# A change to a kernel

A Trainium2 kernel in Tile. Each change is traced through the code before it is run; then its result is given, and at the end why.

## The inputs

From the reference program:

~~~python
D_MODEL = 1024
BATCH = 1
SEQ = 1024
DEPTH = 2
MEM_LEN = 256
BRANCH_WIDTH = D_MODEL // 2
N_BRANCH = 3
DA_QK_DIM = 64
DA_V_DIM = 2 * DA_QK_DIM
DA_WIDTH = BRANCH_WIDTH
DA_HEADS = DA_WIDTH // DA_V_DIM
DA_QK_WIDTH = 2 * DA_HEADS * DA_QK_DIM
RW_HEAD = 64
RW_WIDTH = BRANCH_WIDTH
RW_HEADS = RW_WIDTH // RW_HEAD
RW_DECAY_LORA = 64
RW_AAA_LORA = 64
RW_SHIFT_WIDTH = 3 * RW_WIDTH + RW_DECAY_LORA + RW_AAA_LORA
MU_SPLITS = (RW_WIDTH, 2 * RW_WIDTH, 3 * RW_WIDTH, 3 * RW_WIDTH + RW_DECAY_LORA)
CA_HEADS = 4
CA_WIDTH = BRANCH_WIDTH
CA_HEAD_DIM = CA_WIDTH // CA_HEADS
ROPE_THETA = 500000.0
ROPE_FRAC = 4
Q_BLOCK = 128
NORM_EPS = 1e-6
GN_EPS = 64e-5
IN_SIZES = (
    DA_QK_WIDTH, DA_QK_WIDTH, DA_WIDTH, DA_WIDTH,
    RW_WIDTH, RW_WIDTH, RW_WIDTH, RW_DECAY_LORA, RW_AAA_LORA,
    RW_WIDTH,
    CA_WIDTH, CA_WIDTH,
    N_BRANCH * D_MODEL,
)
IN_WIDTH = sum(IN_SIZES)
IN_SPLITS = tuple(sum(IN_SIZES[:i + 1]) for i in range(len(IN_SIZES) - 1))
def setup_inputs(seed: int = 0) -> dict:
    key = jax.random.key(seed)
    ks = jax.random.split(key, 24)
    L = DEPTH
    n = lambda k, shape, s: s * jax.random.normal(k, shape, jnp.float32)
    return {
        'x': n(ks[0], (BATCH, SEQ, D_MODEL), 1.0),
        'mem': n(ks[1], (BATCH, MEM_LEN, D_MODEL), 1.0),
        'norm_g': 1.0 + n(ks[2], (L, D_MODEL), 0.05),
        'mem_norm_g': 1.0 + n(ks[3], (L, D_MODEL), 0.05),
        'w_in': n(ks[4], (L, D_MODEL, IN_WIDTH), D_MODEL ** -0.5),
        'w_mem_kv': n(ks[5], (L, D_MODEL, 2 * CA_WIDTH), D_MODEL ** -0.5),
        'da_q_norm': 1.0 + n(ks[6], (L, DA_QK_DIM), 0.05),
        'da_k_norm': 1.0 + n(ks[7], (L, DA_QK_DIM), 0.05),
        'da_lambda': n(ks[8], (L, 4, DA_QK_DIM), 0.1),
        'da_subln': 1.0 + n(ks[9], (L, DA_V_DIM), 0.05),
        'rw_mu': jax.random.uniform(ks[10], (L, RW_SHIFT_WIDTH), jnp.float32),
        'rw_w0': -3.0 + n(ks[11], (L, RW_WIDTH), 1.0),
        'rw_w_up': n(ks[12], (L, RW_DECAY_LORA, RW_WIDTH), 0.1),
        'rw_a0': n(ks[13], (L, RW_WIDTH), 0.1),
        'rw_a_up': n(ks[14], (L, RW_AAA_LORA, RW_WIDTH), RW_AAA_LORA ** -0.5),
        'rw_k_k': 0.85 + n(ks[15], (L, RW_WIDTH), 0.05),
        'rw_k_a': 1.0 + n(ks[16], (L, RW_WIDTH), 0.05),
        'rw_r_k': n(ks[17], (L, RW_HEADS, RW_HEAD), 0.1),
        'rw_ln_g': 1.0 + n(ks[18], (L, RW_WIDTH), 0.05),
        'rw_ln_b': n(ks[19], (L, RW_WIDTH), 0.02),
        'ca_q_norm': 1.0 + n(ks[20], (L, CA_HEAD_DIM), 0.05),
        'ca_k_norm': 1.0 + n(ks[21], (L, CA_HEAD_DIM), 0.05),
        'w_branch': n(ks[22], (L, N_BRANCH, BRANCH_WIDTH, D_MODEL), BRANCH_WIDTH ** -0.5),
        'w_out': n(ks[23], (L, D_MODEL, D_MODEL), D_MODEL ** -0.5),
    }
def setup_inputs(seed=0):
    import zlib
    import numpy as np
    out = dict(_drawn_inputs(seed))
    spreads = {}
    factors = {'mem_norm_g': 8.0,
     'da_q_norm': 3.146,
     'da_k_norm': 3.028,
     'da_lambda': 3.619,
     'da_subln': 3.262,
     'rw_a0': 3.156,
     'rw_k_k': 3.698,
     'rw_ln_b': 6.058,
     'ca_q_norm': 8.0,
     'ca_k_norm': 8.0}
    for name, (base, spread) in spreads.items():
        noise = np.random.default_rng([zlib.crc32(name.encode()), seed]).standard_normal(out[name].shape)
        drawn = base * np.exp(spread * noise) if base else spread * noise
        out[name] = __import__('jax').numpy.asarray(drawn.astype(out[name].dtype))
    for name, factor in factors.items():
        out[name] = (out[name] * factor).astype(out[name].dtype)
    return out
~~~

## The kernel

This version passes the check below. Parts that the changes do not touch are left out, as marked.

~~~python
import math
from contextlib import ExitStack
import numpy as np
import concourse.bass as bass
import concourse.tile as tile
from concourse import mybir
from concourse._compat import with_exitstack
F32 = mybir.dt.float32
F32R = mybir.dt.float32r
BF16 = mybir.dt.bfloat16
I32 = mybir.dt.int32
AF = mybir.ActivationFunctionType
ALU = mybir.AluOpType
AX = mybir.AxisListType
P = 128
S = 1024
D = 1024
DEPTH = 2
NK = D // P
M = 256
NT = S // P
C = 64
EPS = 1e-6
GN_EPS = 64e-5
EH = math.exp(-0.5)
NEG = -1e30
# ... lines 27 to 30 left out
_sizes = dict(g=8, mg=8, mu=13, w0=4, a0=4, kk=4, ka=4, rk=4, lg=4, lb=4,
              caq=1, cak=1, daq=1, dak=1, sub=1)
PC, _o = {}, 0
for _k, _n in _sizes.items():
    PC[_k] = (_o, _o + _n)
    _o += _n
NPAR = _o
# ... lines 38 to 40 left out
    CC[_k] = (_o, _o + _n)
    _o += _n
NCON = _o
def constants():
    c = np.zeros((P, NCON), np.float32)
    def part(name):
        return c[:, CC[name][0]:CC[name][1]]
# ... lines 48 to 64 stand in the diff
    ang = (np.arange(S, dtype=np.float32)[None, :] * inv[:, None]).astype(np.float32).astype(np.float64)
# ... lines 66 to 72 stand in the diff
    f = {k: np.asarray(v) for k, v in inp.items()}
    def tiles(w):
        k, c = w.shape[1:]
        return np.ascontiguousarray(w.reshape(L, k // P, P, c // P, P).transpose(0, 3, 2, 1, 4))
    def col(a, n):
        return a.reshape(L, n, P).transpose(0, 2, 1)
    def twice(a):
        return np.concatenate([a, a], axis=1)[:, :, None]
    lam = np.broadcast_to(f["da_lambda"].reshape(L, 1, 256), (L, P, 256))
    par = np.concatenate([
# ... lines 83 to 85 left out
        twice(f["da_q_norm"]), twice(f["da_k_norm"]), f["da_subln"][:, :, None]], axis=2)
    con, att = constants()
    wb = f["w_branch"].reshape(L, 3, 4, P, 4, 256).transpose(0, 1, 4, 3, 2, 5)
    return {
        "xT": np.ascontiguousarray(f["x"][0].T.reshape(NK, P, S)),
        "memT": np.ascontiguousarray(f["mem"][0].T.reshape(NK, P, M).transpose(1, 0, 2)),
        "par": np.ascontiguousarray(par),
        "lam": np.ascontiguousarray(lam),
        "lora": np.ascontiguousarray(np.concatenate([f["rw_w_up"], f["rw_a_up"]], axis=1)),
        "w_in": tiles(f["w_in"]),
        "w_mem": tiles(f["w_mem_kv"]),
        "w_branch": np.ascontiguousarray(wb),
        "w_out": tiles(f["w_out"]),
        "con": con,
        "att": att,
    }
@with_exitstack
def trunk(ctx, tc, io, out, layers=DEPTH, dump=None):
    nc = tc.nc
    PSUM, DRAM = bass.MemoryType.PSUM, bass.MemoryType.DRAM
    cp = ctx.enter_context(tc.tile_pool(name="cp", bufs=1))
    lp = ctx.enter_context(tc.tile_pool(name="lp", bufs=1))
    hp = ctx.enter_context(tc.tile_pool(name="hp", bufs=1))
    wp = ctx.enter_context(tc.tile_pool(name="wp", bufs=2))
    tp = ctx.enter_context(tc.tile_pool(name="tp", bufs=3))
    dp = ctx.enter_context(tc.tile_pool(name="dp", bufs=1, space=DRAM))
    pj = ctx.enter_context(tc.tile_pool(name="pj", bufs=2, space=PSUM))
    pa = ctx.enter_context(tc.tile_pool(name="pa", bufs=2, space=PSUM))
    pu = ctx.enter_context(tc.tile_pool(name="pu", bufs=1, space=PSUM))
    pg = ctx.enter_context(tc.tile_pool(name="pg", bufs=3, space=PSUM))
    con = cp.tile([P, NCON], F32, name="con")
    nc.sync.dma_start(con, io["con"])
    par = cp.tile([P, DEPTH, NPAR], F32, name="par")
# ... lines 119 to 122 left out
    ones = cp.tile([P, 1], F32, name="ones")
    nc.vector.memset(ones, 1.0)
    neh = cp.tile([P, 1], F32, name="neh")
    nc.vector.memset(neh, -0.5 * EH)
    def ttv(o, a, b, op, eng=None):
        (eng or nc.vector).tensor_tensor(o, a, b, op=op)
    def stt(o, a, s, b, op0, op1):
        nc.vector.scalar_tensor_tensor(o, a, s, b, op0=op0, op1=op1)
    def split(hi, lo, src, eng=None):
        nc.scalar.activation(hi, src, AF.Copy)
        ttv(lo, src, hi.bitcast(F32), ALU.subtract, eng)
    def rsqrt(o, ms, n, scale, eps, post=1.0, tag="rs"):
        v = tp.tile([P, 16], F32, name="rs_v", tag=tag + "_v")[:, :n]
        t = tp.tile([P, 16], F32, name="rs_t", tag=tag + "_t")[:, :n]
        i = tp.tile([P, 16], I32, name="rs_i", tag=tag + "_i")[:, :n]
        nc.vector.tensor_scalar(v, ms, scale, eps, op0=ALU.mult, op1=ALU.add)
        nc.vector.tensor_scalar(i, v.bitcast(I32), 1, None, op0=ALU.arith_shift_right)
        nc.vector.tensor_scalar(i, i, -1, 0x5F3759DF, op0=ALU.mult, op1=ALU.add)
        y = i.bitcast(F32)
        for k in range(3):
            ttv(t, y, y, ALU.mult)
            stt(t, t, -0.5, v, ALU.mult, ALU.mult)
            if k < 2:
                stt(y, t, 1.5, y, ALU.add, ALU.mult)
            else:
                stt(o, t, 1.5, y, ALU.add, ALU.mult)
        if post != 1.0:
            nc.vector.tensor_scalar(o, o, post, None, op0=ALU.mult)
    def weight(src, eng=None, wp=wp):
        raw = wp.tile([P, 8 * P], F32, name="w_raw", tag="w_raw")
        hi = wp.tile([P, 8 * P], F32R, name="w_hi", tag="w_hi")
        lo = wp.tile([P, 8 * P], F32R, name="w_lo", tag="w_lo")
        nc.sync.dma_start(raw, src.rearrange("p k c -> p (k c)"))
        with tc.high_priority():
            split(hi, lo, raw, eng or nc.gpsimd)
        return (hi.rearrange("p (k c) -> p k c", k=src.shape[1]),
                lo.rearrange("p (k c) -> p k c", k=src.shape[1]))
    def product(ps, w, act, nk, cols, toks):
# ... lines 161 to 167 stand in the diff
        return slice(h * 512, h * 512 + 512)
    def project(h, l, j, take, eng=None):
        w = weight(io["w_in"][l, j], eng)
        for hf in range(2):
            ps = pj.tile([P, 512], F32, name="ps_pj", tag="pj")
            product(ps, w, h, NK, slice(0, P), half(hf))
            with tc.high_priority():
                take(hf, ps)
    def transpose(o, i):
        nc.tensor.transpose(o, i, ident)
    def token_sums(ps, sq, n, rhs, first=True, last=True):
        c = rhs.shape[-1]
        for j in range(n):
            nc.tensor.matmul(ps[:, j * c:(j + 1) * c], sq[:, j * P:(j + 1) * P], rhs,
                             start=first and j == 0, stop=last, skip_group_check=True)
    def spread(ps, col, n, c):
        b = tp.tile([P, 512], F32, name="spread", tag="t512")
        bv = b[:, :n * P].rearrange("p (j c f) -> p j c f", j=n, c=c)
        nc.scalar.copy(bv, col.rearrange("p (j c) -> p j c", c=c).unsqueeze(3).to_broadcast([P, n, c, P // c]))
        for j in range(n):
            nc.tensor.matmul(ps[:, j * P:(j + 1) * P], b[:, j * P:(j + 1) * P], ident,
                             start=j == 0, stop=True, skip_group_check=True)
    def pcol(l, name, i=0):
# ... lines 191 to 196 stand in the diff
        rsqrt(r, ss[:, :4], 4, 1.0 / D, EPS)
        rb = pg.tile([P, 512], F32, name="ps_rb", tag="g")
        spread(rb, r, 4, 1)
        rbs = tp.tile([P, 512], F32, name="rbs", tag="t512")
        nc.scalar.copy(rbs, rb)
        for k in range(NK):
            t = tp.tile([P, 512], F32, name="h_t", tag="t512")
            stt(t, x1[:, k, :], pcol(l, "g", k), rbs, ALU.mult, ALU.mult)
            split(hh[:, k, half(hf)], hl[:, k, half(hf)], t, nc.gpsimd if k % 3 == 2 else nc.vector)
    def squares(ss, x, k):
        sq = tp.tile([P, 512], F32, name="sq", tag="t512")
        nc.scalar.activation(sq, x, AF.Square)
        token_sums(ss, sq, 4, ones, first=k == 0, last=k == NK - 1)
    def prepare(l):
        q = {}
        q["lora"] = lp.tile([P, 512], F32, name="lora", tag="lora")
        nc.sync.dma_start(q["lora"], io["lora"][l])
        m = lp.tile([P, 13 + 8 + 8 + 4 + 8 + 8], F32, name="misc", tag="misc")
        o = 0
        def take(n):
            nonlocal o
            o += n
            return m[:, o - n:o]
        def pc(name):
            return par[:, l, PC[name][0]:PC[name][1]]
        q["omu"] = take(13)
        nc.vector.tensor_scalar(q["omu"], pc("mu"), -1.0, 1.0, op0=ALU.mult, op1=ALU.add)
        q["hw0"], q["ha0"] = take(4), take(4)
        nc.vector.tensor_scalar(q["hw0"], pc("w0"), 0.5, None, op0=ALU.mult)
        nc.vector.tensor_scalar(q["ha0"], pc("a0"), 0.5, None, op0=ALU.mult)
        q["hka"], q["oka"] = take(4), take(4)
        nc.vector.tensor_scalar(q["hka"], pc("ka"), 0.5, None, op0=ALU.mult)
# ... lines 229 to 236 stand in the diff
        e2, nlam = take(2), take(1)
        lt = tp.tile([P, 512], F32, name="lam", tag="t512")
        nc.sync.dma_start(lt[:, :256], io["lam"][l])
        lv = lt[:, :256].rearrange("p (a b d) -> p a b d", a=2, b=2)
        pr = lt[:, 256:384].rearrange("p (a d) -> p a d", a=2)
        ttv(pr, lv[:, :, 0, :], lv[:, :, 1, :], ALU.mult)
        nc.vector.tensor_reduce(e2, pr, axis=AX.X, op=ALU.add)
        nc.scalar.activation(e2, e2, AF.Exp)
# ... lines 245 to 292 stand in the diff
            nc.scalar.activation(th, ps, AF.Tanh, scale=0.5)
            stt(th, th, 1.0, ps, ALU.add, ALU.mult)
            nc.gpsimd.dma_start(z_d[n, i][:, half(hf)], th)
        project(h, l, j, take)
    def shifted(l, q, mp, mi, hf, ps, carry, o):
        m = mp.tile([P, 513], F32, name="sh_m", bufs=2)
        if hf == 0:
            nc.gpsimd.memset(m[:, 0:1], 0.0)
        else:
            nc.scalar.copy(m[:, 0:1], carry)
        nc.scalar.activation(m[:, 1:513], ps, AF.Identity, scale=pcol(l, "mu", mi))
        if hf == 0:
            nc.scalar.copy(carry, m[:, 512:513])
        stt(o, ps, q["omu"][:, mi:mi + 1], m[:, 0:512], ALU.mult, ALU.add)
    def lora_inputs(l, q, h, mp):
        lw = mp.tile([P, S], F32, name="lw", bufs=1)
        carry = mp.tile([P, 1], F32, name="carry", bufs=4)
        def take(hf, ps):
            shifted(l, q, mp, 12, hf, ps, carry, lw[:, half(hf)])
            nc.scalar.activation(lw[0:64, half(hf)], lw[0:64, half(hf)], AF.Tanh)
        project(h, l, T_LORA, take)
        return lw
    def rwkv_prepare(l, q, h, ch, mp, lw, p):
# ... lines 316 to 318 left out
        for n, t in (("k", T_RWK), ("v", T_RWV), ("r", T_RWR)):
            x[n] = mp.tile([P, S], F32, name=f"sh_{n}", bufs=1)
            carry = mp.tile([P, 1], F32, name="carry", bufs=4)
            project(h, l, t + p, lambda hf, ps: shifted(l, q, mp, "rkv".index(n) * 4 + p, hf, ps, carry,
                                                        x[n][:, half(hf)]))
        for hf in range(2):
            r, k, v = (x[n][:, half(hf)] for n in "rkv")
            cols = slice(p * P, p * P + P)
            pw = pg.tile([P, 512], F32, name="ps_lo", tag="g")
            nc.tensor.matmul(pw, q["lora"][0:64, cols], lw[0:64, half(hf)], start=True, stop=True)
# ... lines 329 to 348 left out
            sq = mp.tile([P, 512], F32, name="r_sq", bufs=1)
            nc.scalar.activation(sq, k, AF.Square, scale=pcol(l, "kk", p))
            ss = pg.tile([P, 512], F32, name="ps_ss", tag="g")
# ... lines 352 to 355 left out
            rb = pg.tile([P, 512], F32, name="ps_rb", tag="g")
# ... lines 357 to 373 left out
            for c4 in range(2):
                for hd in range(2):
                    rows = slice(hd * 64, hd * 64 + 64)
# ... lines 377 to 395 left out
            nc.scalar.copy(vv[0:64, 0], pv[0:64])
            nc.scalar.copy(vv[0:64, 1], pv[64:128])
        return sc, ra, kn, vu, bv, dc
    def rwkv_run(l, q, mp, p, sc, ra, kn, vu, bv, dc):
        scv = sc.rearrange("p c h t -> p t (c h)")
        lt_t = mp.tile([P, 1024], F32, name="inv_l", bufs=1)
        xt = mp.tile([P, 1024], F32, name="inv_x", bufs=1)
        ut = mp.tile([P, 512], F32, name="inv_u", bufs=1)
# ... lines 404 to 411 left out
        for kx in range(31):
            n, w = 31 - kx, kx // 2 + 1
            u = ut[:, :n * w].rearrange("p (a b) -> p a b", b=w)
            ttv(u, lt[:, kx + 1:, kx:kx + 1].to_broadcast([P, n, w]),
                xe[:, kx:kx + 1, :w].to_broadcast([P, n, w]), ALU.mult)
            ttv(xe[:, kx + 1:, :w], xe[:, kx + 1:, :w], u, ALU.add)
# ... lines 418 to 421 left out
        hs = lt_t[96:128].rearrange("p (n j) -> p n j", j=32)
        ph = [pa.tile([P, 512], F32, name="ps_h", tag="a") for _ in range(2)]
# ... lines 424 to 427 left out
        for b in range(2):
            nc.scalar.copy(lt_t[96:128, half(b)], ph[b][96:128, :])
        nc.vector.transpose(scv[64:96, 64:96, :], xt[0:32])
        nc.vector.transpose(scv[96:128, 96:128, :], xt[32:64])
        ph = [pa.tile([P, 512], F32, name="ps_h", tag="a") for _ in range(2)]
        for n in range(32):
            nc.tensor.matmul(ph[n // 16][64:96, (n % 16) * 32:(n % 16) * 32 + 32], hs[:, n, :], scn[96:128, n, 96:128],
# ... lines 435 to 441 stand in the diff
        st = None
        for c in range(16):
            hf, ci = c // 8, c % 8
            v, r = vu[hf], ra[hf]
            a = pa.tile([P, 512], F32, name="ps_a", tag="a")
            for hd in range(2):
                hc = slice(hd * 64, hd * 64 + 64)
                nc.tensor.matmul(a[:, hc], sc[0:64, c, hd, :], v[0:64, ci, hc], start=hd == 0, stop=False,
                                 skip_group_check=True)
            if st is not None:
                nc.tensor.matmul(a[:, :P], r[:, ci, :], st, start=False, stop=False, skip_group_check=True)
            z = mp.tile([P, P], F32, name="cz", bufs=2)
            nc.vector.tensor_copy(z[64:128, :], a[64:128, :P])
            u = pu.tile([P, 512], F32, name="ps_u", tag="u")
            for hd in range(2):
                hc = slice(hd * 64, hd * 64 + 64)
                nc.tensor.matmul(u[64:128, hc], sc[64:128, c, hd, 64:128], z[64:128, hc], start=hd == 0, stop=True,
                                 skip_group_check=True)
            nc.vector.tensor_copy(v[64:128, ci, :], u[64:128, :P])
            if c < 15:
                for hd in range(2):
                    hc = slice(hd * 64, hd * 64 + 64)
                    nc.tensor.matmul(u[hc, P:P + 64], kn[hf][:, ci, hc], v[:, ci, hc], start=hd == 0, stop=True,
                                     skip_group_check=True)
                s2 = sts[c % 2]
                dcc = dc[hf][:, ci:ci + 1]
                if st is not None:
                    sd = mp.tile([P, P], F32, name="sd", bufs=1)
                    nc.vector.tensor_scalar(sd, st, dcc, None, op0=ALU.mult)
                for hd in range(2):
                    hc = slice(hd * 64, hd * 64 + 64)
                    if st is None:
                        nc.vector.tensor_scalar(s2[hc, hc], u[hc, P:P + 64], dcc[hc], None, op0=ALU.mult)
                    else:
                        stt(s2[hc, hc], u[hc, P:P + 64], dcc[hc], sd[hc, hc], ALU.mult, ALU.add)
                st = s2
            for hd in range(2):
                hc = slice(hd * 64, hd * 64 + 64)
                nc.tensor.matmul(a[0:64, hc], sc[64:128, c, hd, 0:64], v[64:128, ci, hc], start=False, stop=True,
# ... lines 481 to 493 stand in the diff
        nc.sync.dma_start(zs, z_d[1, p])
        for hf in range(2):
# ... lines 496 to 502 stand in the diff
            nc.gpsimd.dma_start(y_d[1, p][:, half(hf)], y)
    def cross_prepare(l, q, h, mp, i):
        qT = mp.tile([P, S], F32, name="cq", bufs=2)
        ss = pu.tile([P, 512], F32, name="ps_ss", tag="u")
        def take(hf, ps):
            sq = tp.tile([P, 512], F32, name="sq", tag="t512")
            nc.scalar.copy(qT[:, half(hf)], ps)
            nc.scalar.activation(sq, ps, AF.Square)
            token_sums(ss[:, hf * 4:], sq, 4, ones, first=hf == 0)
        project(h, l, T_CAQ + i, take)
        es = mp.tile([P, NT], F32, name="ces", bufs=2)
        rsqrt(es, ss[:, :NT], NT, 1.0 / P, EPS, post=P ** -0.5)
        return qT, es
    def cross_run(mp, kT, vm, i, qT, es):
        zs = mp.tile([P, S], F32, name="zs", bufs=1)
        nc.sync.dma_start(zs, z_d[2, i])
        pT = [mp.tile([P, S], F32, name="dwT", bufs=2) for _ in range(2)]
        for t2 in range(4):
            ps = pg.tile([P, 512], F32, name="ps_c", tag="g")
            for u in range(2):
                t = t2 * 2 + u
                nc.tensor.matmul(ps[:, u * M:u * M + M], qT[:, t * P:t * P + P], kT[:, i, :], start=True, stop=True)
# ... lines 525 to 527 left out
            nc.vector.tensor_reduce(mx, pv, axis=AX.X, op=ALU.max)
            stt(mx, mx, -1.0, es[:, t2 * 2:t2 * 2 + 2], ALU.mult, ALU.mult)
            e = mp.tile([P, 2, M], F32, name="ce", bufs=2)
            for u in range(2):
                t = t2 * 2 + u
                nc.scalar.activation(e[:, u, :], pv[:, u, :], AF.Exp, scale=es[:, t:t + 1], bias=mx[:, u:u + 1],
# ... lines 534 to 536 left out
                nc.vector.tensor_scalar(e[:, u, :], e[:, u, :], ls[:, u:u + 1], None, op0=ALU.mult)
            pt = pa.tile([P, 512], F32, name="ps_t", tag="a")
            for u in range(2):
                for m in range(2):
                    transpose(pt[:, (m * 2 + u) * P:(m * 2 + u + 1) * P], e[:, u, m * P:m * P + P])
            for m in range(2):
                nc.vector.tensor_copy(pT[m][:, t2 * 256:t2 * 256 + 256], pt[:, m * 256:m * 256 + 256])
        for hf in range(2):
# ... lines 545 to 559 stand in the diff
                nc.scalar.activation(g[:, half(hf)], ps, AF.Identity, scale=pcol(l, "da" + n))
                nc.scalar.activation(sq, ps, AF.Square)
                token_sums(ss[:, hf * 8:], sq, 4, hind, first=hf == 0)
            project(h, l, tl + i, take)
            if n == "q":
                rsqrt(es.rearrange("p t c -> p (t c)"), ss[:, :16], 16, 1.0 / 64, EPS, post=0.125)
            else:
                r = mp.tile([P, 16], F32, name="dkr", bufs=2)
                rsqrt(r, ss[:, :16], 16, 1.0 / 64, EPS)
                for hf in range(2):
# ... lines 570 to 584 stand in the diff
            nc.scalar.copy(vt, ps)
            pt = pu.tile([P, 512], F32, name="ps_t", tag="u")
            for j in range(4):
                transpose(pt[:, j * P:j * P + P], vt[:, j * P:j * P + P])
# ... lines 589 to 598 stand in the diff
            nk = (t + 1) * P
# ... lines 600 to 606 stand in the diff
                for b in range(nb):
# ... lines 608 to 615 stand in the diff
                    pss.append((ps, n))
# ... lines 617 to 623 stand in the diff
                if nb == 2:
                    ttv(ls[:, 0:1], ls[:, 0:1], ls[:, 1:2], ALU.add)
                ee.append(e)
                ll.append(ls)
            cf = mp.tile([P, 2], F32, name="dcf", bufs=2)
            nc.vector.reciprocal(cf[:, 0:1], ll[0][:, 0:1])
            nc.vector.reciprocal(cf[:, 1:2], ll[1][:, 0:1])
            stt(cf[:, 1:2], cf[:, 1:2], ll[0][:, 0:1], q["nlam"], ALU.mult, ALU.mult)
            stt(ee[0][:, :nk], ee[1][:, :nk], cf[:, 1:2], ee[0][:, :nk], ALU.mult, ALU.add)
            wT = mp.tile([P, NT, P], F32, name="dwT", bufs=2)
            for b in range(nb):
                n = min(4, t + 1 - b * 4)
                pt = pa.tile([P, 512], F32, name="ps_t", tag="a")
                for j in range(n):
                    transpose(pt[:, j * P:j * P + P], ee[0][:, (b * 4 + j) * P:(b * 4 + j + 1) * P])
                dst = wT[:, b * 4:b * 4 + n, :].rearrange("p t k -> p (t k)")
                if b == 0:
                    nc.scalar.copy(dst, pt[:, :n * P])
                else:
                    nc.vector.tensor_copy(dst, pt[:, :n * P])
            po = pa.tile([P, 512], F32, name="ps_o", tag="a")
            for j in range(t + 1):
                nc.tensor.matmul(po[:, :P], wT[:, j, :], v[:, j, :], start=j == 0, stop=j == t)
# ... lines 647 to 659 stand in the diff
        for ni, n in enumerate((1, 2, 0)):
            yh = [mp.tile([P, S], F32R, name="yh", bufs=4) for _ in range(4)]
            yl = [mp.tile([P, S], F32R, name="yl", bufs=4) for _ in range(4)]
            for i in range(4):
                yr = mp.tile([P, S], F32, name="yr", bufs=2)
                nc.sync.dma_start(yr, y_d[n, i])
                split(yh[i], yl[i], yr, nc.vector)
            for dd in range(4):
                wb = weight(io["w_branch"][l, n, dd], wp=mp)
                for d2 in range(2):
                    d = dd * 2 + d2
                    wg = weight(io["w_in"][l, T_GATE + n * 8 + d])
                    for hf in range(2):
                        ps = pj.tile([P, 512], F32, name="ps_pj", tag="pj")
                        product(ps, wg, h, NK, slice(0, P), half(hf))
                        tg = tp.tile([P, 512], F32, name="tg", tag="t512")
                        nc.scalar.activation(tg, ps, AF.Tanh, scale=0.5)
                        pb = pg.tile([P, 512], F32, name="ps_b", tag="g")
                        k3 = 0
                        for i in range(4):
                            for a, b in ((0, yh), (0, yl), (1, yh)):
                                nc.tensor.matmul(pb, wb[a][:, i, d2 * P:d2 * P + P], b[i][:, half(hf)],
                                                 start=k3 == 0, stop=k3 == 11)
                                k3 += 1
                        if ni == 0:
                            stt(mg[:, d, half(hf)], tg, 1.0, pb, ALU.add, ALU.mult)
                        else:
                            stt(tg, tg, 1.0, pb, ALU.add, ALU.mult)
# ... lines 688 to 698 stand in the diff
                w = weight(io["w_out"][l, d])
# ... lines 700 to 716 stand in the diff
            for k in range(NK):
# ... lines 718 to 723 stand in the diff
            with tc.tile_pool(name="rwp", bufs=1) as mp:
                lw = lora_inputs(l, q, h, mp)
                for p in range(4):
                    unit = rwkv_prepare(l, q, h, ch, mp, lw, p)
                    silu(h, l, T_RWZ + p, 1, p)
                    if p < 3:
                        rwkv_run(l, q, ch, p, *unit)
                        silu(h, l, T_CAZ + p, 2, p)
                        silu(h, l, T_DAZ + p, 0, p)
            rwkv_run(l, q, ch, 3, *unit)
# ... lines 734 to 740 stand in the diff
                        ahead = cross_prepare(l, q, h, mp, i + 1) if i < 3 else None
# ... lines 742 to 758 stand in the diff
            with tc.tile_pool(name="mep", bufs=1) as mp:
                merge(l, h, mp, mg)
            if dump is not None and l == layers - 1:
                dump(nc, y_d=y_d, z_d=z_d, mg=mg)
            hn = new_h() if l < layers - 1 else None
            with tc.tile_pool(name="oup", bufs=1) as mp:
                project_out(l, mp, mg, hn)
            h = hn
def kernel(**inputs):
# ... lines 768 to 770 left out
    arrays, io = {}, {}
    for name, a in layout(inputs).items():
        arrays[f"in_{name}_dram"] = a
        io[name] = nc.dram_tensor(f"in_{name}_dram", a.shape, F32, kind="ExternalInput").ap()
    out = nc.dram_tensor("out_0_dram", (NK, P, S), F32, kind="ExternalOutput").ap()
    with tile.TileContext(nc) as tc:
        trunk(tc, io, out)
    r = _run(nc, [arrays], core_ids=[0])
    return np.ascontiguousarray(r.results[0]["out_0_dram"].reshape(D, S).T)[None]
~~~

## The check

Each version is built for the chip and then run in the instruction-level simulator with its race detector on. The run must end, and the outputs must be finite and agree with the reference within bounds. A version can fail by a data race, a semaphore race, a deadlock, NaN or inf, wrong values, a read of memory that it has not written, or a refusal by the build. The simulator fills memory that was never written with NaN and refuses most reads of bytes that still belong to an earlier tile. Tile gives a tile its slot at its first write; tiles of one tag take their slots in the order in which the code first writes them, while other ready work may be reordered; a deadlock over slots is found when the kernel is built.

## Change 1, to the kernel above

~~~diff
--- before.py
+++ after.py
@@ -48,17 +48,12 @@
     part("ident")[:] = np.eye(P)
     blk = np.arange(P) // 64
     part("bones")[:] = blk[:, None] == blk[None, :]
-    att = np.zeros((P, 2 * S + 2 * P), np.float32)
-    perm = att[:, 2 * S:2 * S + P]
-    for b in (0, 64):
-        for d in range(8):
-            perm[b + d + 8, b + d] = -1.0
-            perm[b + d, b + d + 8] = 1.0
+    att = np.zeros((P, 2 * S + P), np.float32)
     s = np.arange(64)[:, None]
     t = np.arange(64)[None, :]
     m = np.concatenate([s <= t, s < t], axis=1)
     part("mask")[:] = np.concatenate([m, m], axis=0)
-    att[:, 2 * S + P:] = np.where(np.arange(P)[:, None] >= np.arange(P)[None, :], 0.0, NEG)
+    att[:, 2 * S:] = np.where(np.arange(P)[:, None] >= np.arange(P)[None, :], 0.0, NEG)
     part("hind")[:] = blk[:, None] == np.arange(2)[None, :]
     part("one").reshape(P, 8, 65)[:, :, 0] = 1.0
     inv = (np.float32(1.0) / (np.float32(500000.0) ** (np.arange(0, 16, 2, dtype=np.float32) / np.float32(16)))).astype(np.float32)
@@ -66,7 +61,7 @@
     att[:, :S] = 1.0
     for b in (0, 8, 64, 72):
         att[b:b + 8, :S] = np.cos(ang)
-        att[b:b + 8, S:2 * S] = np.sin(ang)
+        att[b:b + 8, S:2 * S] = np.sin(ang) if b % 64 else -np.sin(ang)
     return c, att
 def layout(inp):
     L = DEPTH
@@ -161,7 +156,7 @@
         n = 0
         for k in range(nk):
             for a, b in ((0, 0), (0, 1), (1, 0)):
-                nc.tensor.matmul(ps, w[a][:, k, cols], act[b][:, k, toks],
+                nc.tensor.matmul(ps, w[a][:, k, cols], act[b][k] if toks is None else act[b][:, k, toks],
                                  start=n == 0, stop=n == 3 * nk - 1)
                 n += 1
     def half(h):
@@ -191,6 +186,7 @@
         return par[:, l, PC[name][0] + i:PC[name][0] + i + 1]
     y_d = dp.tile([3, 4, P, S], F32, name="y_d")
     z_d = dp.tile([3, 4, P, S], F32, name="z_d")
+    kv_d = dp.tile([DEPTH, 8, P, M], F32, name="kv_d")
     x_d = dp.tile([NK, P, S], F32, name="x_d")
     def normed(l, hf, x1, ss, hh, hl):
         r = tp.tile([P, 4], F32, name="h_r", tag="h_r")
@@ -229,8 +225,6 @@
         nc.vector.tensor_scalar(q["oka"], pc("ka"), -0.5, 1.0, op0=ALU.mult, op1=ALU.add)
         q["nkk"] = take(4)
         nc.vector.tensor_scalar(q["nkk"], pc("kk"), -1.0, None, op0=ALU.mult)
-        q["gqk"] = take(1)
-        ttv(q["gqk"], pc("caq"), pc("cak"), ALU.mult)
         lam_init = 0.8 - 0.6 * math.exp(-0.3 * l)
         q["sub"] = take(1)
         nc.vector.tensor_scalar(q["sub"], pc("sub"), 1.0 - lam_init, None, op0=ALU.mult)
@@ -245,48 +239,50 @@
         stt(nlam, e2[:, 1:2], -lam_init, e2[:, 0:1], ALU.add, ALU.subtract)
         q["nlam"] = nlam
         return q
-    def memory(l, q, ap):
-        kT = ap.tile([P, 4, M], F32, name="kT", bufs=1)
-        vm = ap.tile([P, 4, 2, P], F32, name="vm", bufs=1)
-        with tc.tile_pool(name="mp", bufs=1) as mp:
-            mt = mp.tile([P, NK, M], F32, name="mt")
-            nc.sync.dma_start(mt, io["memT"])
-            ss = pg.tile([P, 512], F32, name="ps_ss", tag="g")
+    def memory(mp, gqk):
+        mt = mp.tile([P, NK, M], F32, name="mt")
+        nc.sync.dma_start(mt, io["memT"])
+        ss = pg.tile([P, 512], F32, name="ps_ss", tag="g")
+        for k in range(NK):
+            sq = tp.tile([P, 512], F32, name="sq", tag="t512")[:, :M]
+            nc.scalar.activation(sq, mt[:, k, :], AF.Square)
+            token_sums(ss, sq, 2, ones, first=k == 0, last=k == NK - 1)
+        r = tp.tile([P, 2], F32, name="m_r", tag="m_r")
+        rsqrt(r, ss[:, :2], 2, 1.0 / D, EPS)
+        rb = pg.tile([P, 512], F32, name="ps_rb", tag="g")
+        spread(rb, r, 2, 1)
+        rbs = mp.tile([P, M], F32, name="m_rb")
+        nc.scalar.copy(rbs, rb[:, :M])
+        for l in range(layers):
+            mh = mp.tile([P, NK, M], F32R, name="mh", bufs=2)
+            ml = mp.tile([P, NK, M], F32R, name="ml", bufs=2)
             for k in range(NK):
-                sq = tp.tile([P, 512], F32, name="sq", tag="t512")[:, :M]
-                nc.scalar.activation(sq, mt[:, k, :], AF.Square)
-                token_sums(ss, sq, 2, ones, first=k == 0, last=k == NK - 1)
-            r = tp.tile([P, 2], F32, name="m_r", tag="m_r")
-            rsqrt(r, ss[:, :2], 2, 1.0 / D, EPS)
-            rb = pg.tile([P, 512], F32, name="ps_rb", tag="g")
-            spread(rb, r, 2, 1)
-            mh = mp.tile([P, NK, M], F32R, name="mh")
-            ml = mp.tile([P, NK, M], F32R, name="ml")
-            for k in range(NK):
-                stt(mt[:, k, :], mt[:, k, :], pcol(l, "mg", k), rb[:, :M], ALU.mult, ALU.mult)
-                split(mh[:, k, :], ml[:, k, :], mt[:, k, :])
+                t = mp.tile([P, M], F32, name="m_t", bufs=2)
+                stt(t, mt[:, k, :], pcol(l, "mg", k), rbs, ALU.mult, ALU.mult)
+                split(mh[:, k, :], ml[:, k, :], t)
             for j in range(8):
                 w = weight(io["w_mem"][l, j])
                 ps = pj.tile([P, 512], F32, name="ps_pj", tag="pj")[:, :M]
                 product(ps, w, (mh, ml), NK, slice(0, P), slice(0, M))
-                kv = mp.tile([P, M], F32, name="kv", bufs=1)
+                kv = mp.tile([P, M], F32, name="kv", bufs=2)
                 nc.scalar.copy(kv, ps)
+                o = mp.tile([P, M], F32, name="kvo", bufs=2)
                 if j < 4:
-                    s2 = mp.tile([P, M], F32, name="ks", bufs=1)
+                    s2 = mp.tile([P, M], F32, name="ks", bufs=2)
                     nc.scalar.activation(s2, ps, AF.Square)
-                    ss = pg.tile([P, 512], F32, name="ps_ss", tag="g")
+                    ss = pa.tile([P, 512], F32, name="ps_ss", tag="a")
                     token_sums(ss, s2, 2, ones)
-                    r = tp.tile([P, 2], F32, name="m_r", tag="m_r")
-                    rsqrt(r, ss[:, :2], 2, 1.0 / P, EPS)
-                    rb = pg.tile([P, 512], F32, name="ps_rb", tag="g")
+                    r = mp.tile([P, 2], F32, name="k_r", bufs=2)
+                    rsqrt(r, ss[:, :2], 2, 1.0 / P, EPS, tag="kr")
+                    rb = pa.tile([P, 512], F32, name="ps_rb", tag="a")
                     spread(rb, r, 2, 1)
-                    stt(kT[:, j, :], kv, q["gqk"], rb[:, :M], ALU.mult, ALU.mult)
+                    stt(o, kv, gqk[:, l:l + 1], rb[:, :M], ALU.mult, ALU.mult)
                 else:
-                    pt = pg.tile([P, 512], F32, name="ps_t", tag="g")
+                    pt = pu.tile([P, 512], F32, name="ps_t", tag="u")
                     for t in range(2):
                         transpose(pt[:, t * P:(t + 1) * P], kv[:, t * P:(t + 1) * P])
-                    nc.vector.tensor_copy(vm[:, j - 4, :, :], pt[:, :M].rearrange("p (t d) -> p t d", t=2))
-        return kT, vm
+                    nc.vector.tensor_copy(o, pt[:, :M])
+                nc.gpsimd.dma_start(kv_d[l, j], o)
     def silu(h, l, j, n, i):
         def take(hf, ps):
             th = tp.tile([P, 512], F32, name="z_t", tag="t512")
@@ -435,7 +431,7 @@
                              start=True, stop=True)
         for b in range(2):
             nc.vector.tensor_copy(scn[64:96, b * 16:b * 16 + 16, 96:128], ph[b][64:96, :].rearrange("p (n t) -> p n t", t=32))
-        yn = mp.tile([P, 8, P], F32, name="yn", bufs=1)
+        yn = mp.tile([P, 8, P], F32, name="inv_x", bufs=1)
         sts = [mp.tile([P, P], F32, name="st", bufs=2) for _ in range(2)]
         for s2 in sts:
             nc.gpsimd.memset(s2, 0.0)
@@ -481,13 +477,14 @@
                                  skip_group_check=True)
             nc.scalar.copy(yn[(c % 2) * 64:(c % 2) * 64 + 64, c // 2, :], a[0:64, :P])
         yv = yn.rearrange("p t (h f) -> p (t h) f", h=2)
-        t1 = mp.tile([P, 1024], F32, name="inv_x", bufs=1)
         mean = mp.tile([P, 16], F32, name="gn_m", bufs=1)
         nc.vector.tensor_reduce(mean, yv, axis=AX.X, op=ALU.add)
         nc.vector.tensor_scalar(mean, mean, 1.0 / 64, None, op0=ALU.mult)
         ttv(yv, yv, mean.unsqueeze(2).to_broadcast([P, 16, 64]), ALU.subtract)
-        nc.scalar.activation(t1, yn.rearrange("p t f -> p (t f)"), AF.Square)
-        nc.vector.tensor_reduce(mean, t1.rearrange("p (n f) -> p n f", f=64), axis=AX.X, op=ALU.add)
+        for hf in range(2):
+            t1 = mp.tile([P, 512], F32, name="inv_u", bufs=1)
+            nc.scalar.activation(t1, yn[:, hf * 4:hf * 4 + 4, :].rearrange("p t f -> p (t f)"), AF.Square)
+            nc.vector.tensor_reduce(mean[:, hf * 8:hf * 8 + 8], t1.rearrange("p (n f) -> p n f", f=64), axis=AX.X, op=ALU.add)
         rsqrt(mean, mean, 16, 1.0 / 64, GN_EPS, tag="gn")
         ttv(yv, yv, mean.unsqueeze(2).to_broadcast([P, 16, 64]), ALU.mult)
         zs = mp.tile([P, S], F32, name="inv_l", bufs=1)
@@ -496,7 +493,7 @@
             ps = pa.tile([P, 512], F32, name="ps_y", tag="a")
             for j in range(4):
                 transpose(ps[:, j * P:(j + 1) * P], yn[:, hf * 4 + j, :])
-            y = mp.tile([P, 512], F32, name="y_o", bufs=1)
+            y = mp.tile([P, 512], F32, name="y_o", bufs=2)
             nc.scalar.activation(y, ps, AF.Identity, scale=pcol(l, "lg", p), bias=pcol(l, "lb", p))
             ttv(y, y, bv[hf], ALU.add, nc.gpsimd)
             ttv(y, y, zs[:, half(hf)], ALU.mult, nc.gpsimd)
@@ -545,15 +542,15 @@
             ps = pg.tile([P, 512], F32, name="ps_o", tag="g")
             for m in range(2):
                 nc.tensor.matmul(ps, vm[:, i, m, :], pT[m][:, half(hf)], start=m == 0, stop=m == 1)
-            y = tp.tile([P, 512], F32, name="y_o", tag="t512")
+            y = mp.tile([P, 512], F32, name="ce", bufs=2)
             ttv(y, ps, zs[:, half(hf)], ALU.mult)
             nc.gpsimd.dma_start(y_d[2, i][:, half(hf)], y)
     def diff_prepare(l, q, h, mp, rope, i):
-        cos, sin, perm, identb, negb = rope
+        cos, sin, rot = rope
         es = mp.tile([P, NT, 2], F32, name="des", bufs=2)
         qk = {}
         for n, tl in (("k", T_DAK), ("q", T_DAQ)):
-            g = mp.tile([P, S], F32, name="dg", bufs=1)
+            g = mp.tile([P, S], F32, name="d" + n, bufs=1)
             ss = pu.tile([P, 512], F32, name="ps_ss", tag="u")
             def take(hf, ps):
                 sq = tp.tile([P, 512], F32, name="sq", tag="t512")
@@ -570,15 +567,15 @@
                     rb = pu.tile([P, 512], F32, name="ps_rb", tag="u")
                     spread(rb, r[:, hf * 8:hf * 8 + 8], 4, 2)
                     ttv(g[:, half(hf)], g[:, half(hf)], rb, ALU.mult)
-            o = mp.tile([P, S], F32, name="d" + n, bufs=2)
+            for c in (0, 64):
+                nc.sync.dma_start(rot[n][c:c + 8, :], g[c + 8:c + 16, :])
+                nc.sync.dma_start(rot[n][c + 8:c + 16, :], g[c:c + 8, :])
             for hf in range(2):
-                pr = pu.tile([P, 512], F32, name="ps_pr", tag="u")
-                nc.tensor.matmul(pr, perm, g[:, half(hf)], start=True, stop=True)
                 sn = mp.tile([P, 512], F32, name="dsn", bufs=3)
-                ttv(sn, pr, sin[:, half(hf)], ALU.mult)
-                ttv(o[:, half(hf)], g[:, half(hf)], cos[:, half(hf)], ALU.mult, nc.gpsimd)
-                ttv(o[:, half(hf)], o[:, half(hf)], sn, ALU.add, nc.gpsimd)
-            qk[n] = o
+                ttv(sn, rot[n][:, half(hf)], sin[:, half(hf)], ALU.mult, nc.gpsimd)
+                ttv(g[:, half(hf)], g[:, half(hf)], cos[:, half(hf)], ALU.mult)
+                ttv(g[:, half(hf)], g[:, half(hf)], sn, ALU.add)
+            qk[n] = g
         v = mp.tile([P, NT, P], F32, name="dv", bufs=2)
         def take_v(hf, ps):
             vt = mp.tile([P, 512], F32, name="dsn", bufs=3)
@@ -589,10 +586,22 @@
             nc.scalar.copy(v[:, hf * 4:hf * 4 + 4, :].rearrange("p t d -> p (t d)"), pt)
         project(h, l, T_DAV + i, take_v)
         return qk, v, es
-    def diff_run(l, q, mp, rope, i, qk, v, es):
-        cos, sin, perm, identb, negb = rope
-        zs = mp.tile([P, S], F32, name="zs", bufs=2)
+    def diff_run(l, q, mp, identb, negb, i, qk, v, es):
+        zs = mp.tile([P, S], F32, name="zs", bufs=1)
         nc.sync.dma_start(zs, z_d[0, i])
+        qs = [mp.tile([P, S], F32R, name="dqs", bufs=2) for _ in range(2)]
+        kh = [mp.tile([P, S], F32R, name="dkh", bufs=2) for _ in range(2)]
+        kl = mp.tile([P, S], F32R, name="dkl", bufs=1)
+        rows = (slice(0, 64), slice(64, 128))
+        for hf in range(2):
+            hs = half(hf)
+            for c in range(2):
+                a, b = rows[c], rows[1 - c]
+                nc.scalar.activation(qs[c][a, hs], qk["q"][a, hs], AF.Copy)
+                ttv(qs[c][b, hs], qk["q"][a, hs], qs[c][a, hs].bitcast(F32), ALU.subtract)
+                nc.scalar.activation(kh[c][a, hs], qk["k"][a, hs], AF.Copy)
+                nc.gpsimd.dma_start(kh[c][b, hs], kh[c][a, hs])
+                ttv(kl[a, hs], qk["k"][a, hs], kh[c][a, hs].bitcast(F32), ALU.subtract)
         ov = mp.tile([P, NT, P], F32, name="dov", bufs=1)
         oss = mp.tile([P, NT], F32, name="doss", bufs=2)
         for t in range(NT):
@@ -600,7 +609,6 @@
             nb = 1 if nk <= 512 else 2
             ee, ll = [], []
             for c in range(2):
-                rows = slice(c * 64, c * 64 + 64)
                 mx = mp.tile([P, 2], F32, name="dmx", bufs=4)
                 ls = mp.tile([P, 2], F32, name="dls", bufs=4)
                 pss = []
@@ -608,8 +616,11 @@
                     n = min(512, nk - b * 512)
                     ps = pg.tile([P, 512], F32, name="ps_d", tag="g")
                     last = b == nb - 1
-                    nc.tensor.matmul(ps[:, :n], qk["q"][rows, t * P:t * P + P], qk["k"][rows, b * 512:b * 512 + n],
-                                     start=True, stop=not last, skip_group_check=True)
+                    tok, key = slice(t * P, t * P + P), slice(b * 512, b * 512 + n)
+                    nc.tensor.matmul(ps[:, :n], qs[c][:, tok], kh[c][:, key], start=True, stop=False,
+                                     skip_group_check=True)
+                    nc.tensor.matmul(ps[:, :n], qs[c][rows[c], tok], kl[rows[c], key], start=False, stop=not last,
+                                     skip_group_check=True)
                     if last:
                         nc.tensor.matmul(ps[:, n - P:n], identb, negb, start=False, stop=True, skip_group_check=True)
                     nc.vector.tensor_reduce(mx[:, b:b + 1], ps[:, :n], axis=AX.X, op=ALU.max)
@@ -617,7 +628,7 @@
                 if nb == 2:
                     ttv(mx[:, 0:1], mx[:, 0:1], mx[:, 1:2], ALU.max)
                 stt(mx[:, 0:1], mx[:, 0:1], -1.0, es[:, t, c:c + 1], ALU.mult, ALU.mult)
-                e = mp.tile([P, S], F32, name="de", bufs=3)
+                e = mp.tile([P, S], F32, name="de", bufs=4)
                 for b, (ps, n) in enumerate(pss):
                     nc.scalar.activation(e[:, b * 512:b * 512 + n], ps[:, :n], AF.Exp, scale=es[:, t, c:c + 1],
                                          bias=mx[:, 0:1], accum_out=ls[:, b:b + 1])
@@ -647,13 +658,13 @@
             nc.scalar.activation(ov[:, t, :], po[:, :P], AF.Identity, scale=cf[:, 0:1])
             jk = mp.tile([P, P], F32, name="djk", bufs=2)
             nc.scalar.activation(jk, ov[:, t, :], AF.Square, accum_out=oss[:, t:t + 1])
-        rsqrt(oss, oss, NT, 1.0 / P, EPS)
+        rsqrt(oss, oss, NT, 1.0 / P, EPS, tag="ds")
         ttv(ov, ov, oss.unsqueeze(2).to_broadcast([P, NT, P]), ALU.mult)
         for hf in range(2):
             pt = pa.tile([P, 512], F32, name="ps_t", tag="a")
             for j in range(4):
                 transpose(pt[:, j * P:j * P + P], ov[:, hf * 4 + j, :])
-            y = tp.tile([P, 512], F32, name="y_o", tag="t512")
+            y = mp.tile([P, 512], F32, name="dy", bufs=2)
             stt(y, pt, q["sub"], zs[:, half(hf)], ALU.mult, ALU.mult)
             nc.gpsimd.dma_start(y_d[0, i][:, half(hf)], y)
     def merge(l, h, mp, mg):
@@ -688,11 +699,14 @@
                             ttv(mg[:, d, half(hf)], mg[:, d, half(hf)], tg, ALU.add)
     def project_out(l, mp, mg, hnext):
         last = l == layers - 1
+        def parts(hf):
+            mh = [mp.tile([P, 512], F32R, name="mh", bufs=9) for _ in range(NK)]
+            ml = [mp.tile([P, 512], F32R, name="ml", bufs=9) for _ in range(NK)]
+            for k in range(NK):
+                split(mh[k], ml[k], mg[:, k, half(hf)], nc.vector)
+            return mh, ml
+        m = parts(0)
         for hf in range(2):
-            mh = mp.tile([P, NK, 512], F32R, name="mh", bufs=1)
-            ml = mp.tile([P, NK, 512], F32R, name="ml", bufs=1)
-            for k in range(NK):
-                split(mh[:, k, :], ml[:, k, :], mg[:, k, half(hf)], nc.vector)
             x1 = mp.tile([P, NK, 512], F32, name="x1", bufs=1)
             ss = pg.tile([P, 512], F32, name="ps_ss", tag="g")
             for d in range(NK):
@@ -700,17 +714,21 @@
                 xo = mp.tile([P, 512], F32, name="xo", bufs=3)
                 nc.sync.dma_start(xo, (io["xT"] if l == 0 else x_d)[d][:, half(hf)])
                 ps = pj.tile([P, 512], F32, name="ps_pj", tag="pj")
-                product(ps, w, (mh, ml), NK, slice(0, P), slice(0, 512))
+                product(ps, w, m, NK, slice(0, P), None)
                 stt(x1[:, d, :], ps, 0.25, xo, ALU.mult, ALU.add)
                 nc.gpsimd.dma_start((out if last else x_d)[d][:, half(hf)], x1[:, d, :])
                 if not last:
                     squares(ss, x1[:, d, :], d)
+            if hf == 0:
+                m = parts(1)
             if not last:
                 normed(l + 1, hf, x1, ss, *hnext)
     def new_h():
         return (hp.tile([P, NK, S], F32R, name="hh", tag="hh"), hp.tile([P, NK, S], F32R, name="hl", tag="hl"))
     h = new_h()
-    with tc.tile_pool(name="x0", bufs=2) as mp:
+    gqk = cp.tile([P, DEPTH], F32, name="gqk")
+    ttv(gqk, par[:, :, PC["caq"][0]], par[:, :, PC["cak"][0]], ALU.mult)
+    with tc.tile_pool(name="mem", bufs=1) as mm, tc.tile_pool(name="x0", bufs=2) as mp:
         for hf in range(2):
             x1 = mp.tile([P, NK, 512], F32, name="x1")
             ss = pg.tile([P, 512], F32, name="ps_ss", tag="g")
@@ -718,6 +736,7 @@
                 nc.sync.dma_start(x1[:, k, :], io["xT"][k][:, half(hf)])
                 squares(ss, x1[:, k, :], k)
             normed(0, hf, x1, ss, *h)
+        memory(mm, gqk)
     for l in range(layers):
         q = prepare(l)
         with tc.tile_pool(name="ch", bufs=1) as ch:
@@ -734,7 +753,10 @@
             silu(h, l, T_CAZ + 3, 2, 3)
             silu(h, l, T_DAZ + 3, 0, 3)
             with tc.tile_pool(name="kvp", bufs=1) as kp:
-                kT, vm = memory(l, q, kp)
+                kT = kp.tile([P, 4, M], F32, name="kT")
+                vm = kp.tile([P, 4, 2, P], F32, name="vm")
+                nc.sync.dma_start(kT, kv_d[l, 0:4].rearrange("j p m -> p j m"))
+                nc.sync.dma_start(vm.rearrange("p j t d -> p j (t d)"), kv_d[l, 4:8].rearrange("j p m -> p j m"))
                 with tc.tile_pool(name="cap", bufs=2) as mp:
                     unit = cross_prepare(l, q, h, mp, 0)
                     for i in range(4):
@@ -742,17 +764,22 @@
                         cross_run(mp, kT, vm, i, *unit)
                         unit = ahead
         with tc.tile_pool(name="atp", bufs=2) as mp:
-            att = mp.tile([P, 2 * S + 2 * P], F32, name="att", bufs=1)
-            nc.sync.dma_start(att, io["att"])
+            att = mp.tile([P, 2 * S], F32, name="att", bufs=1)
+            nc.sync.dma_start(att, io["att"][:, :2 * S])
+            neg = tp.tile([P, 512], F32, name="neg", tag="t512")[:, :P]
+            nc.sync.dma_start(neg, io["att"][:, 2 * S:])
             identb = mp.tile([P, P], BF16, name="identb", bufs=1)
             negb = mp.tile([P, P], BF16, name="negb", bufs=1)
             nc.scalar.copy(identb, ident)
-            nc.scalar.copy(negb, att[:, 2 * S + P:])
-            rope = (att[:, :S], att[:, S:2 * S], att[:, 2 * S:2 * S + P], identb, negb)
+            nc.scalar.copy(negb, neg)
+            rot = {n: mp.tile([P, S], F32, name="rot_" + n, bufs=1) for n in "kq"}
+            for n in "kq":
+                nc.gpsimd.memset(rot[n], 0.0)
+            rope = (att[:, :S], att[:, S:], rot)
             unit = diff_prepare(l, q, h, mp, rope, 0)
             for i in range(4):
                 ahead = diff_prepare(l, q, h, mp, rope, i + 1) if i < 3 else None
-                diff_run(l, q, mp, rope, i, *unit)
+                diff_run(l, q, mp, identb, negb, i, *unit)
                 unit = ahead
         with tc.tile_pool(name="mgp", bufs=1) as mp1:
             mg = mp1.tile([P, NK, S], F32, name="mg")
~~~

### Trace

1. Hunks, in order.
- `constants`: `perm` goes, `att` is `2 * S + P` wide, and sin rows 0-7 and 64-71 are negated.
- `product`: `act[b][k]` when `toks is None`.
- New DRAM tile `kv_d`; `q["gqk"]` moves to a `cp` tile `gqk`.
- `memory`: runs once for both layers, uses `pg`, `pa`, `pu`, and stores to `kv_d`.
- `rwkv_run`: `yn` takes tag `inv_x`, `t1` takes `inv_u` per half, `y_o` gets 2 slots.
- `cross_run`: `y` takes tag `ce`.
- `diff_prepare`: `g` is named `dk`/`dq` with `bufs=1`, the rotation comes by DMA into `rot`, and rope runs in place.
- `diff_run`: new F32R tiles `qs`, `kh`, `kl`, two score matmuls, `de` 4 slots, tags `ds`, `dy`.
- `project_out`: `parts`, 8 tiles per tag with `bufs=9`.
- Main: pool `mem`, loads of `kT`/`vm`, `neg`, zeroed `rot`.

2. Rope signs. Old: `perm[b + d + 8, b + d] = -1.0` as lhsT gives `pr[d] = -g[d+8]` and `pr[d+8] = g[d]`. New: `rot[c:c+8] = g[c+8:c+16]`, `rot[c+8:c+16] = g[c:c+8]`. For b = 0 and 64, `b % 64` is 0, so the table holds `-sin`; for 8 and 72 it holds `+sin`. The products match. Other rows of `rot` are written by `nc.gpsimd.memset(rot[n], 0.0)`, and sin is 0 there. The DMAs read `g` before the in-place `cos` multiply in code order, a write-after-read that Tile tracks on the tile.

3. `memory` values. `mt` is now kept unscaled, and each layer forms `t` from `mt`, `pcol(l, "mg", k)` and `rbs`. `rbs` is an SBUF copy, so the `pg` slot of `rb` frees at once. For j = 0..3, `o` is the scaled key; for j = 4..7, `o` holds `(t d)` columns, reloaded through `"p j t d -> p j (t d)"`. All 16 blocks `kv_d[l, j]` are written before the `kT`/`vm` loads, ordered through the `dp` tile. `gqk` is written before `memory(mm, gqk)` with shape [128, 2]. In `pa`, `ss` frees after `rsqrt` and `rb` takes the second slot, so no cycle forms.

4. `yn` on tag `inv_x`, one slot shared with `xt`. Does `xt` have a reader after the first write of `yn`? The last printed readers are `nc.vector.transpose(scv[64:96, 64:96, :], xt[0:32])` and the one below it. The first write of `yn` is at c = 0, and it depends on `sc`, which those transposes fill. `t1` on `inv_u` follows `ut`, last used in the `kx` loop. Half 0 covers tokens 0..3, 8 groups of 64, into `mean[:, 0:8]`. `mean` was already consumed by the subtract before it is overwritten, so the statistics are intact.

5. `y` on tag `ce`: [128, 512] is the same 2 KiB as `e` [128, 2, 256]. Each `e` is read only by transposes inside its `t2` trip, and all four precede the `y` writes.

6. `parts`. `parts(0)` fills slots 1-8 of each tag. In `parts(1)`, k = 0 takes the ninth slot, and k = 1..7 wait on half-0 tiles, whose last reader is the `d = 7` product of half 0. Those matmuls and their weights stand earlier in code and need nothing from `parts(1)`, so the slots free.

7. `dk`/`dq` with one slot. Trip i = 0 traces `ahead = diff_prepare(l, q, h, mp, rope, i + 1)` before `diff_run(..., i, *unit)`. Before the change, `dg` was scratch, and the result `o` had `bufs=2`. Now `g` is the result: `qk[n] = g`, with `bufs=1`.
- `g_k(0)` lives until its last reader in `diff_run(0)`, `ttv(kl[a, hs], qk["k"][a, hs], ...)` at hf = 1, c = 1.
- `g_k(1)` is first written in `take` of `diff_prepare(1)`, so that write waits for the split in `diff_run(0)`.
Does the split need anything that `diff_prepare(1)` holds? It writes `qs`, `kh` (2 slots each, two tiles) and `kl` (one slot). These tags first appear in `diff_run(0)`, so their slots are free. It reads only `qk` of unit 0. It uses no `pj`, `pu` or `t512` tile. Ready work under other tags may be reordered, so the split runs first and releases `dk` and `dq`.

8. The same question on later trips. At i = 1, `g(2)` waits on the split of `diff_run(1)`, which needs the `dqs`, `dkh`, `dkl` slots released by the last score matmul of `diff_run(0)` at t = 7. `diff_run(0)` uses `pg`, `pa`, its own `mp` tags, `ds` for `rsqrt` and `dy` for `y`. Under the shared tags `rs` and `t512`, those tiles would have queued behind earlier `diff_prepare` tiles; the new names take them off those tags. `diff_run(0)` precedes `diff_prepare(2)` in code, and `diff_prepare(1)` is unblocked by step 7. `des` and `dv` have 2 slots: unit 2 waits on `diff_run(0)` only. At i = 3 there is no `ahead`. A stalled `take` holds up to two `pj` banks and one `pu` bank, none wanted by `diff_run`. Lines 617-623 and 647-659 as printed allocate nothing in `tp`. The chain is acyclic on every trip.

9. Score arithmetic. For c = 0, `qs[0]` rows 0-63 hold q_hi and rows 64-127 q_lo; `kh[0]` holds k_hi in both halves. The first matmul gives (q_hi + q_lo)·k_hi with `start=True`. The second adds q_hi·k_lo over `rows[c]`. For c = 1 the halves swap. Every row of `qs`, `kh`, `kl` is written for both `hf`. Both SBUF inputs of each subtract start at `a`; only the output of the `qs` subtract starts at `b`, a 64-partition move of the kind the Trainium skill, page "VectorE: DVE Perf Modes", does not forbid, since the check it describes compares inputs only.

10. `nc.gpsimd.dma_start(kh[c][b, hs], kh[c][a, hs])` has an F32R destination. The Trainium skill, page "DMA: Bandwidth & Descriptors", states that such a destination always counts as a cast, allowed from GpSimd only. It is issued from GpSimd, so it is legal.

11. PSUM order of the score group. The K = 128 matmul, the K = 64 matmul at rows 0-63 or 64-127, and the bf16 `identb` matmul write one bank. The Trainium skill, page "PSUM — Partial Sum Buffer", warns of two row tiles of one tiling mode on one bank. Here only one 64-row tile touches a given `ps`; c = 0 and c = 1 take separate `pg` tiles, and two live tiles never share a bank.

12. Space per partition in `atp`, KiB: att 8, rot 8, des small, dk 4, dq 4, dsn 6, dv 8, zs 4, dqs 8, dkh 8, dkl 4, dov 4, de 16, dwT 8, djk 1, dy 4, bf16 0.5: about 96, against about 75 before. `hp` 64, `wp` 24, `tp` about 8 and `lp` 2.3 give 98, so 194 plus `cp`, whose `_csizes` line is left out. At start: `mem` 8 + 1 + 32 + about 8 = 49, `x0` 32, total 179 plus `cp`. `oup` grows 4 KiB: 36 + 16 + 6 + `mg` 32 + 98 = 188. All sit under about 208 with room for a small `cp`.

13. No printed line gives a certain fault. The riskiest places are the single-slot `dk`/`dq` (a deadlock if the split could not move ahead), closed by the fresh tags `dqs`, `dkh`, `dkl`, and the in-tile F32R copy, closed by its GpSimd issue. A build refusal over F32R operands or space remains possible. The forecast is a pass.

Verdict before the run: it passes the check (chance of passing: 62 in 100).

### Result

The version passed the check.

## Why change 1 passed

A near version was refused by the build:

~~~text
ValueError: only gpsimd can initiate dmas that cast (dtypes that differ, or float32r to float32r), but attempted to cast in_=AP(tensor=Tile(name='dkh_7032', shape=VecI64([128, 1024]), dtype=dt.float32r, base_partition=0, manual_sbuf_range=None, manual_base_name=None, donated_from=None), offset=0, ap=[[1024, 64], [1, 512]], const_val=None, runtime_checks=(), dep_tracking_offset=None) to out=AP(tensor=Tile(name='dkh_7032', shape=VecI64([128, 1024]), dtype=dt.float32r, base_partition=0, manual_sbuf_range=None, manual_base_name=None, donated_from=None), offset=65536, ap=[[1024, 64], [1, 512]], const_val=None, runtime_checks=(), dep_tracking_offset=None)
  line 804, in kernel: trunk(tc, io, out)
[cut]
~~~

From that version to this one:

~~~diff
--- before.py
+++ after.py
@@ -601,5 +601,5 @@
                 ttv(qs[c][b, hs], qk["q"][a, hs], qs[c][a, hs].bitcast(F32), ALU.subtract)
                 nc.scalar.activation(kh[c][a, hs], qk["k"][a, hs], AF.Copy)
-                nc.sync.dma_start(kh[c][b, hs], kh[c][a, hs])
+                nc.gpsimd.dma_start(kh[c][b, hs], kh[c][a, hs])
                 ttv(kl[a, hs], qk["k"][a, hs], kh[c][a, hs].bitcast(F32), ALU.subtract)
         ov = mp.tile([P, NT, P], F32, name="dov", bufs=1)
~~~

The line most exposed to a refusal by the build is the copy that fills the other half of the key tile in `diff_run`: `nc.gpsimd.dma_start(kh[c][b, hs], kh[c][a, hs])`. `kh` is allocated as `F32R`, so both sides of this DMA are float32r. The message agrees with the rule cited in step 10: a float32r destination counts as a cast, and only GpSimd may issue a casting DMA.

The near version issued the same copy with `nc.sync.dma_start`, and the build stopped with "only gpsimd can initiate dmas that cast". The message names tile `dkh_7032`, offset 0 to offset 65536, which is 64 partitions of 1024 elements: the trip c = 0, hf = 0, rows 0-63 to rows 64-127. The `rot` copies stay on `nc.sync` because `g` and `rot` are `F32`.

The other risk was `dk`/`dq` with `bufs=1` while `diff_prepare(i + 1)` is traced first. The split at the head of `diff_run` writes only `dqs`, `dkh`, `dkl`, so it can run first and release `dk` and `dq`; the build found no cycle. Behaviour on the chip: not run.

The trace in hindsight. Step 10 decided it: F32R destination, issued from GpSimd; steps 7 and 8 closed the slot risk. Step 8 is false in "Lines 617-623 and 647-659 as printed allocate nothing in `tp`": `rsqrt(oss, oss, NT, 1.0 / P, EPS, tag="ds")` allocates three `tp` tiles under the tags `ds_v`, `ds_t`, `ds_i`, which `diff_prepare` does not use, so the conclusion stands. Step 5 is false in "read only by transposes": the in-place `nc.vector.tensor_scalar(e[:, u, :], e[:, u, :], ...)` also reads `e`, inside the same `t2` trip, so the conclusion stands. In step 4, "tokens 0..3" are the blocks 0..3 of `yn`, 128 tokens each. Step 4 rested on left-out readers of `xt`; step 12 on the left-out `_csizes` line and a guessed `tp`. The pass settles space, F32R operands and the slot cycle for the build, and steps 9 and 11 for the simulator only.

To carry over. When a change adds a DMA whose destination access pattern is float32r, even a copy inside one tile, check that it is issued with `nc.gpsimd.dma_start`, since the build treats it as a cast.
